# A change to a kernel

A Trainium2 kernel in Tile for eight cores. Each change is traced through the code before it is run; then its result is given, and at the end why.

## The inputs

From the reference program:

~~~python
D_MODEL = 1024
BATCH = 1
SEQ = 1024
DEPTH = 1
ATT_HEADS = 16
ATT_KV_HEADS = 2
ATT_HEAD_DIM = 64
ATT_WIDTH = ATT_HEADS * ATT_HEAD_DIM
KV_WIDTH = ATT_KV_HEADS * ATT_HEAD_DIM
WINDOW = 128
ATT_BLOCK = 128
REL_BUCKETS = 32
REL_MAX_DIST = 128
SG_GROUPS = 8
SG_CHUNK = 128
SG_WIDTH = 1024
SG_GROUP_DIM = SG_WIDTH // SG_GROUPS
SSM_WIDTH = 2 * D_MODEL
SSM_HEAD_DIM = 64
SSM_HEADS = SSM_WIDTH // SSM_HEAD_DIM
SSM_GROUPS = 4
SSM_STATE = 128
SSM_CONV = 4
SSM_CHUNK = 128
SSM_CONV_DIM = SSM_WIDTH + 2 * SSM_GROUPS * SSM_STATE
N_BRANCHES = 3
IN_SIZES = (ATT_WIDTH, KV_WIDTH, KV_WIDTH, ATT_WIDTH,
            SG_WIDTH, SG_WIDTH, SG_WIDTH,
            SSM_WIDTH, SSM_CONV_DIM, SSM_HEADS,
            N_BRANCHES * D_MODEL)
IN_COLS = sum(IN_SIZES)
EPS = 1e-6
kernel_name = "hybrid_swa_sgu_ssd_gated_merge"
_first_inputs = setup_float32
_narrow_inputs = setup_float32
~~~

The reference program's inputs, by name, type and shape, before any split over the cores:

~~~text
x: bfloat16 [1, 1024, 1024]
w_in: bfloat16 [1, 1024, 13600]
norm_pre: bfloat16 [1, 1024]
norm_post: bfloat16 [1, 1024]
rel_bias: bfloat16 [32, 16]
att_sinks: bfloat16 [1, 16]
sg_ln_g: bfloat16 [1, 1024]
sg_ln_b: bfloat16 [1, 1024]
sg_w: bfloat16 [1, 8, 128, 128]
sg_b: bfloat16 [1, 8, 128]
ssm_conv_w: bfloat16 [1, 4, 3072]
ssm_conv_b: bfloat16 [1, 3072]
ssm_dt_bias: bfloat16 [1, 32]
ssm_a_log: bfloat16 [1, 32]
ssm_d: bfloat16 [1, 32]
ssm_norm_g: bfloat16 [1, 2048]
w_br_att: bfloat16 [1, 1024, 1024]
w_br_sg: bfloat16 [1, 1024, 1024]
w_br_ssm: bfloat16 [1, 2048, 1024]
w_out: bfloat16 [1, 1024, 1024]
~~~

## The kernel

This version passes the check below.

~~~python
import math
import numpy as np
import ml_dtypes
import concourse.bass as bass
from concourse import mybir
from concourse.libnrt import PhysicalAddress, get_dma_mask_from_physical, logical_to_physical_core_id
from concourse.kernels.custom_comms.mesh import (
    tile_mesh_allgather_device,
    tile_mesh_alltoall_device,
)
BF = mybir.dt.bfloat16
F32 = mybir.dt.float32
ACT = mybir.ActivationFunctionType
OP = mybir.AluOpType
AX = mybir.AxisListType
EPS = 1e-6
GROUPS = [list(range(8))]
C_Q, C_K, C_V, C_ZA, C_U, C_VS, C_ZS, C_ZM, C_XBC, C_DT, C_G = (
    0, 1024, 1152, 1280, 2304, 3328, 4352, 5376, 7424, 10496, 10528)
C_XS, C_B, C_C = C_XBC, C_XBC + 2048, C_XBC + 2560
def input_shard_spec():
    m = ("core_a", "core_b", "hbm")
    return {
        "ssm_d": (None, m), "ssm_dt_bias": (None, m), "ssm_a_log": (None, m), "att_sinks": (None, m),
        "sg_ln_g": (None, m), "sg_ln_b": (None, m), "ssm_norm_g": (None, m), "rel_bias": (None, m),
        "x": (None, m, None),
        "sg_w": (None, m, None, None), "sg_b": (None, m, None),
    }
def _bf(a):
    return np.ascontiguousarray(np.asarray(a, dtype=np.float32)).astype(ml_dtypes.bfloat16)
def physical(logical, parity):
    return logical_to_physical_core_id(logical, parity, trn_type="TRN2")
def _bucket_table():
    dist = np.arange(128)
    d = np.maximum(dist, 1).astype(np.float32)
    large = 16 + (np.log(d / np.float32(16)) / np.float32(math.log(128 / 16)) * np.float32(16)).astype(np.int32)
    large = np.minimum(large, 31)
    return np.where(dist < 16, dist, large)
def kernel(tc, ins, outs):
    nc = tc.nc
    w_in = ins["w_in"][0]
    out = outs[0]
    V, S, P, T = nc.vector, nc.scalar, nc.gpsimd, nc.tensor
    i128 = np.arange(128)
    onehot = np.zeros((33, 384), np.float32)
    bk = _bucket_table()
    for i in range(384):
        dist = 255 - i
        if 0 <= dist < 128:
            onehot[bk[dist], i] = 1.0
        else:
            onehot[32, i] = -1e30
    consts = np.concatenate([
        np.eye(128),
        np.eye(128)[::-1],
        (i128[:, None] <= i128[None, :]),
        (i128[:, None] > i128[None, :]),
    ], axis=1).astype(np.float32)
    c_dram = nc.inline_tensor(_bf(consts), name="c_mats")
    oh_dram = nc.inline_tensor(_bf(onehot), name="c_onehot")
    from contextlib import ExitStack
    with ExitStack() as es:
        cp = es.enter_context(tc.sbuf_pool(name="const", bufs=1))
        wp = es.enter_context(tc.sbuf_pool(name="wts", bufs=1))
        ap_ = es.enter_context(tc.sbuf_pool(name="act", bufs=1))
        rp = es.enter_context(tc.sbuf_pool(name="rot", bufs=2))
        dp = es.enter_context(tc.tile_pool(name="dr", bufs=1, space=bass.MemoryType.DRAM))
        pp = es.enter_context(tc.psum_pool(name="pp", bufs=3))
        ps_ = es.enter_context(tc.psum_pool(name="ps", bufs=3))
        pt = es.enter_context(tc.psum_pool(name="pt", bufs=2))
        def PP():
            return pp.tile([128, 512], F32, name="ppt", tag="pp")
        def PS():
            return ps_.tile([128, 512], F32, name="pst", tag="ps")
        def PT():
            return pt.tile([128, 1024], BF, name="ptt", tag="pt")
        xres = cp.tile([128, 1024], BF, name="xres")
        nc.sync.dma_start(out=xres[:], in_=ins["x"][0])
        cm = cp.tile([128, 512], BF, name="cm")
        nc.scalar.dma_start(out=cm[:], in_=c_dram[:, :])
        ident, anti, LT, U = (cm[:, i * 128:(i + 1) * 128] for i in range(4))
        rows = cp.tile([26, 128], BF, name="rows")
        rows8 = cp.tile([8, 128], BF, name="rows8")
        nc.scalar.dma_start(out=rows8[:], in_=ins["norm_pre"][0].rearrange("(k p) -> k p", p=128))
        pid = nc.sync.partition_id()
        gp = nc.gpsimd.partition_id()
        nhalf = cp.tile([128, 8], F32, name="nhalf")
        V.memset(nhalf[:], -0.5)
        epst = cp.tile([128, 1], F32, name="epst")
        V.memset(epst[:], EPS)
        S.preload_act_table_set("natural_log_exp_and_others")
        mark = [None]
        def paced(dma):
            if mark[0] is not None:
                tc.add_manual_dep(dma.ins, mark[0].ins.name, mybir.DependencyInfo(mybir.DependencyClass.Sync, mybir.DependencyReason.DATA),
                                  reason="pace the weight loads")
            return dma
        def powh(a):
            P.tensor_tensor(a, a, nhalf[:, 0:a.shape[1]], OP.pow)
        w_e = wp.tile([128, 8, 1024], BF, name="w_e", tag="we")
        def eload(off, n, d):
            paced(nc.sync.dma_start(out=w_e[:, :, d:d + n], in_=w_in[:, bass.ds(off, n)].rearrange("(k p) c -> p k c", p=128)))
            return w_e[:, :, d:d + n]
        def wload(cols, n, name):
            t = wp.tile([128, 8, n], BF, name=name, tag=name)
            paced(nc.sync.dma_start(out=t[:], in_=w_in[:, bass.ds(cols, n)].rearrange("(k p) c -> p k c", p=128)))
            return t
        pgrp = (pid // 2) * 128
        w_sv = w_e[:, :, 512:644]
        w_kv = wp.tile([128, 8, 256], BF, name="w_kv", tag="w_k")
        nc.sync.dma_start(out=w_kv[:], in_=w_in[:, C_K:C_K + 256].rearrange("(k p) c -> p k c", p=128))
        w_q = wload(pid * 128 + C_Q, 128, "w_q")
        eload(pid * 128 + C_VS, 128, 512)
        rel = cp.tile([33, 2], BF, name="rel")
        V.memset(rel[:], 1.0)
        nc.gpsimd.dma_start(out=rel[0:32, :], in_=ins["rel_bias"][:, :])
        oh = cp.tile([33, 384], BF, name="oh")
        nc.gpsimd.dma_start(out=oh[:], in_=oh_dram[:, :])
        order = tc.manual_schedule(engines={mybir.EngineType.SP})
        es.enter_context(order)
        ptc = PT()
        T.transpose(ptc[:, 0:8], rows8[:], ident[0:8, 0:8])
        gpre = cp.tile([128, 8], F32, name="gpre")
        V.tensor_copy(gpre[:], ptc[:, 0:8])
        ones = cp.tile([128, 128], BF, name="ones")
        V.memset(ones[:], 1.0)
        bvec = cp.tile([2, 384], BF, name="bvec")
        bdr = dp.tile([2, 384], BF, name="bdr")
        bias = cp.tile([128, 2, 256], BF, name="bias")
        def u_bias():
            pb = PS()
            T.matmul(pb[0:2, 0:384], lhsT=rel[:], rhs=oh[:], start=True, stop=True)
            yield
            V.tensor_copy(bvec[:], pb[0:2, 0:384])
            nc.sync.dma_start(out=bdr[:, :], in_=bvec[:])
        W = {}
        gpost = cp.tile([128, 1024], BF, name="gpost")
        w_g = wp.tile([128, 8, 384], BF, name="w_g", tag="wg")
        wb = {}
        def load(nm, b=0):
            if nm == "dt":
                eload(pid * 4 + C_DT, 4, 640)
            elif nm == "B":
                W["B"] = eload(pgrp + C_B, 128, 0)
            elif nm == "C":
                W["C"] = eload(pgrp + C_C, 128, 128)
            elif nm == "xs":
                W["xs"] = eload(pid * 256 + C_XS, 256, 256)
            elif nm == "zm":
                W["zm"] = eload(pid * 256 + C_ZM, 256, 644)
            elif nm in ("za", "u", "zs"):
                W[nm] = wload(pid * 128 + {"za": C_ZA, "u": C_U, "zs": C_ZS}[nm], 128, "w_" + nm)
            elif nm == "bias":
                toep = bass.AP(bdr.tensor, bdr.offset, [[1, 128], [384, 2], [1, 256]])
                nc.sync.dma_start(out=bias[:], in_=toep)
            elif nm == "g":
                paced(nc.sync.dma_start(out=w_g[:, :, b * 128:(b + 1) * 128],
                                        in_=w_in[:, bass.ds(pid * 128 + C_G + 1024 * b, 128)].rearrange("(k p) c -> p k c", p=128)))
            elif nm == "gpost":
                paced(nc.sync.dma_start(out=gpost[:], in_=ins["norm_post"][:, :].to_broadcast([128, 1024])))
            else:
                kt, tg = {"w_br_att": (8, "watt"), "w_br_sg": (8, "xsg"), "w_br_ssm": (16, "wssm"), "w_out": (8, "we")}[nm]
                if nm not in wb:
                    wb[nm] = wp.tile([128, kt, 1024], BF, name=nm, tag=tg)
                for j in range(2 * b, 2 * b + 2):
                    paced(nc.sync.dma_start(out=wb[nm][:, j], in_=ins[nm][0, j * 128:(j + 1) * 128, :]))
        def ld(nm, b=0):
            load(nm, b)
            yield
        own = ap_.tile([128, 8, 128], BF, name="own", tag="F2")
        hp = [ap_.tile([128, 8, 4, 128], BF, name=f"hp{j}", tag=f"hp{j}") for j in range(2)]
        def hcol(k, h):
            return hp[k // 4][:, 4 * h:4 * h + 4, k % 4, :]
        def hrow(k, r):
            return hp[k // 4][:, r, k % 4, :]
        xn = rp.tile([128, 1024], BF, name="xn", tag="xn")
        ss = rp.tile([128, 1], F32, name="ss", tag="ss")
        S.activation(xn[:], xres[:], ACT.Square, accum_out=ss[:])
        rs = rp.tile([128, 1], F32, name="rs", tag="rs")
        S.activation(rs[:], ss[:], ACT.Ln, scale=1.0 / 1024, bias=epst[:])
        S.activation(rs[:], rs[:], ACT.Exp, scale=-0.5)
        V.tensor_scalar(xn[:], xres[:], rs[:], None, OP.mult)
        for j in range(2):
            tp = PT()
            for k in range(4):
                T.transpose(tp[:, k * 128:(k + 1) * 128], xn[:, 512 * j + k * 128:512 * j + (k + 1) * 128], ident)
            ks = slice(4 * j, 4 * j + 4)
            mark[0] = V.tensor_tensor(own[:, ks], tp[:, 0:512].rearrange("p (k s) -> p k s", k=4),
                            gpre[:, ks].unsqueeze(2).to_broadcast([128, 4, 128]), OP.mult)
        cw, cb = ins["ssm_conv_w"][0], ins["ssm_conv_b"]
        g256 = gp * 256
        ggrp = (gp // 2) * 128
        dtb = cp.tile([128, 8], BF, name="dtb")
        for t, off in enumerate((g256, g256 + 128, ggrp + 2048, ggrp + 2560)):
            nc.gpsimd.dma_start(out=rows[4 * t:4 * t + 4, :], in_=cw[:, bass.ds(off, 128)])
        nc.gpsimd.dma_start(out=rows[16:18, :], in_=cb[:, bass.ds(g256, 256)].rearrange("a (t c) -> (a t) c", t=2))
        nc.gpsimd.dma_start(out=rows[18:20, :], in_=cb[:, 2048:3072].rearrange("a (t c) -> (a t) c", t=2)[:, bass.ds(ggrp, 128)])
        nc.gpsimd.dma_start(out=dtb[:, 0:4], in_=ins["ssm_dt_bias"][:, :].to_broadcast([128, 4]))
        nc.gpsimd.dma_start(out=dtb[:, 4:8], in_=ins["ssm_a_log"][:, :].to_broadcast([128, 4]))
        pool_order = tc.manual_schedule(engines={mybir.EngineType.Pool, mybir.EngineType.SP})
        pool_order.__enter__()
        with tc.collective(replica_groups=GROUPS, shared_outs=[hp[0][:], hp[1][:]], sems=2) as cc:
            for j in range(2):
                cc.remote_dma_broadcast_einops(hp[j][:].rearrange("p r k s -> p r (k s)"), own[:, 4 * j:4 * j + 4].rearrange("p k s -> p (k s)"),
                                               remote_sem=cc.sems[j], repeat="R p f -> S p R f")
            for j in range(2):
                cc.wait_inc(cc.sems[j], 16, acquire=[hp[j][:]])
        for t in range(2):
            nc.gpsimd.dma_start(
                out=rows[20 + t:21 + t, :].rearrange("a (h e) -> a h e", e=64),
                in_=ins["ssm_d"][:, 2 * t:2 * t + 2].unsqueeze(2).to_broadcast([1, 2, 64]))
        nc.gpsimd.dma_start(out=rows[22:23, :], in_=ins["sg_ln_g"][:, :])
        nc.gpsimd.dma_start(out=rows[23:24, :], in_=ins["sg_ln_b"][:, :])
        nc.gpsimd.dma_start(out=rows[24:26, :], in_=ins["ssm_norm_g"][0].rearrange("(k p) -> k p", p=128))
        snk = cp.tile([128, 2], BF, name="snk")
        nc.gpsimd.dma_start(out=snk[:], in_=ins["att_sinks"][:, :].to_broadcast([128, 2]))
        sgw = cp.tile([128, 128], BF, name="sgw")
        nc.gpsimd.dma_start(out=sgw[:], in_=ins["sg_w"][0, 0])
        sgb = cp.tile([1, 128], BF, name="sgb")
        nc.gpsimd.dma_start(out=sgb[:], in_=ins["sg_b"][0])
        kvs = ap_.tile([128, 8, 192], BF, name="kvs", tag="C4", padded_shape=[128, 8, 258])
        kvr = ap_.tile([128, 8, 192], BF, name="kvr")
        wkd = ap_.tile([128, 8, 2, 128], BF, name="wkd", tag="B4")
        def u_kv():
            for g in range(2):
                V.tensor_copy(wkd[:, :, g, :].rearrange("p k (d c) -> p k d c", d=2),
                              w_kv[:, :, 64 * g:64 * g + 64].unsqueeze(2).to_broadcast([128, 8, 2, 64]))
            pk = PS()
            for g in range(2):
                for k in range(8):
                    T.matmul(pk[:, 128 * g:128 * g + 128], lhsT=wkd[:, k, g, :],
                             rhs=own[:, k, :], start=(k == 0), stop=(k == 7))
            for k in range(8):
                T.matmul(pk[:, 256:384], lhsT=own[:, k, :], rhs=w_kv[:, k, 128:256], start=(k == 0), stop=(k == 7))
            yield
            for g in range(2):
                V.tensor_copy(kvs[:, 4 * g:4 * g + 4, 0:128], pk[:, 128 * g:128 * g + 128].unsqueeze(1).to_broadcast([128, 4, 128]))
                S.activation(kvs[:, 4 * g:4 * g + 4, 128:192], pk[:, 256 + 64 * g:320 + 64 * g].unsqueeze(1).to_broadcast([128, 4, 64]), ACT.Copy, scale=0.5)
            tile_mesh_alltoall_device(tc, kvr[:], kvs[:], replica_groups=GROUPS)
        def u_q():
            ps = [PP(), PP()]
            for j in range(2):
                for h in range(2):
                    for k in range(4 * j, 4 * j + 4):
                        T.matmul(ps[h][:], lhsT=w_q[:, k, :], rhs=hcol(k, h), start=(k == 0), stop=(k == 7))
            yield
            for h in range(2):
                mark[0] = S.activation(qT[:, h * 512:(h + 1) * 512], ps[h][:], ACT.Copy, scale=0.125)
        cols = cp.tile([128, 26], F32, name="cols")
        cwh = cp.tile([128, 20], F32, name="cwh")
        def u_cols():
            ptc2 = PT()
            T.transpose(ptc2[:, 0:26], rows[:], ident[0:26, 0:26])
            yield
            V.tensor_copy(cols[:], ptc2[:, 0:26])
            V.tensor_scalar(cwh[:], cols[:, 0:20], 0.5, None, OP.mult)
        wT = cp.tile([128, 128], BF, name="wT")
        sgc = cp.tile([128, 128], F32, name="sgc")
        bsb = cp.tile([128, 128], F32, name="bsb")
        def u_sgc():
            pw = PT()
            T.transpose(pw[:, 0:128], sgw[:], ident)
            V.tensor_tensor(wT[:], pw[:, 0:128], LT, OP.mult)
            yield
            yield
            pc = PS()
            T.matmul(pc[:, 0:128], lhsT=ones[:], rhs=wT[:], start=True, stop=True)
            T.matmul(pc[:, 128:256], lhsT=ones[0:1, :], rhs=sgb[:], start=True, stop=True)
            V.tensor_copy(bsb[:], pc[:, 128:256])
            V.scalar_tensor_tensor(sgc[:], pc[:, 0:128], cols[:, 23:24], bsb[:], OP.mult, OP.add)
        def mmT(w, h):
            ps = PP()
            for k in range(8):
                T.matmul(ps[:], lhsT=w[:, k, :], rhs=hcol(k, h), start=(k == 0), stop=(k == 7))
            return ps
        def u_copy(w, dst, h, scale):
            ps = mmT(w(), h)
            yield
            mark[0] = S.activation(dst[:, h * 512:(h + 1) * 512], ps[:], ACT.Copy, scale=scale)
        def u_silu(w, dst, h):
            ps = mmT(w(), h)
            yield
            th = rp.tile([128, 512], BF, name="zth", tag="cth")
            S.activation(th[:], ps[:], ACT.Tanh, scale=0.5)
            mark[0] = V.scalar_tensor_tensor(dst[:, h * 512:(h + 1) * 512], th[:], 1.0, ps[:], OP.add, OP.mult)
        qT = ap_.tile([128, 1024], BF, name="qT", tag="A4", padded_shape=[128, 2048])
        vs = ap_.tile([128, 8, 128], BF, name="vs")
        dtr = ap_.tile([128, 8, 4], F32, name="dtr")
        st6 = ap_.tile([128, 8, 6], F32, name="st6")
        st = ap_.tile([128, 8, 2], F32, name="st")
        def u_sv(i):
            ps = PP()
            for k in range(8):
                T.matmul(ps[:, 0:132], lhsT=hrow(k, i), rhs=w_sv[:, k, :], start=(k == 0), stop=(k == 7))
            yield
            mark[0] = S.copy(vs[:, i, :], ps[:, 0:128])
            S.copy(dtr[:, i, :], ps[:, 128:132])
            V.bn_stats(st6[:, i, :], vs[:, i, :])
            V.bn_aggr(st[:, i, :], st6[:, i, :])
        stall = ap_.tile([128, 8, 16], F32, name="stall")
        def u_stats():
            tile_mesh_allgather_device(tc, stall[:], st[:].rearrange("p a b -> p (a b)"), "R p f -> S p R f", replica_groups=GROUPS)
            yield
        osb = ap_.tile([128, 16, 64], BF, name="osb")
        sk4 = cp.tile([128, 2, 2], F32, name="sk4")
        def u_att(m):
            if m == 0:
                V.tensor_copy(sk4[:], snk[:].unsqueeze(1).to_broadcast([128, 2, 2]))
            pl = [PS(), PS()]
            for h in range(2):
                T.matmul(pl[h][:], lhsT=anti, rhs=bias[:, h, :].unsqueeze(1).to_broadcast([128, 2, 256]), start=True, stop=False)
            for b in range(2):
                n = 2 * m + b
                for h in range(2):
                    hpt = slice(64 * h, 64 * h + 64)
                    j0 = 0 if n else 128
                    T.matmul(pl[h][:, 256 * b + j0:256 * b + 256], lhsT=qT[hpt, n * 128:(n + 1) * 128],
                             rhs=kvr[hpt, (n - 1 if n else 0):n + 1, 0:128], start=False, stop=(b == 1))
            yield
            mx = rp.tile([128, 2, 2], F32, name="mx", tag="mx")
            nm = rp.tile([128, 2, 2], F32, name="nm", tag="nm")
            es_ = rp.tile([128, 2, 2], F32, name="es", tag="es")
            sm = rp.tile([128, 2, 2], F32, name="sm", tag="sm")
            p_ = rp.tile([128, 2, 512], BF, name="p_", tag="raw")
            for h in range(2):
                if m:
                    V.tensor_reduce(mx[:, :, h], pl[h][:].rearrange("p (b j) -> p b j", b=2), AX.X, OP.max)
                else:
                    V.tensor_reduce(mx[:, 0:1, h], pl[h][:, 128:256], AX.X, OP.max)
                    V.tensor_reduce(mx[:, 1:2, h], pl[h][:, 256:512], AX.X, OP.max)
            V.tensor_tensor(mx[:], mx[:], sk4[:], OP.max)
            V.tensor_scalar(nm[:], mx[:], -1.0, None, OP.mult)
            V.tensor_tensor(es_[:], sk4[:], nm[:], OP.add)
            S.activation(es_[:], es_[:], ACT.Exp)
            for h in range(2):
                for b in range(2):
                    j0, j1 = 256 * b + (0 if m or b else 128), 256 * b + 256
                    S.activation(p_[:, h, j0:j1], pl[h][:, j0:j1], ACT.Exp, bias=nm[:, b, h:h + 1], accum_out=sm[:, b, h:h + 1])
            yield
            tp = PT()
            q0 = 0 if m else 1
            for h in range(2):
                for j in range(q0, 4):
                    T.transpose(tp[:, (h * 4 + j) * 128:(h * 4 + j + 1) * 128], p_[:, h, j * 128:(j + 1) * 128], ident)
            V.tensor_tensor(sm[:], sm[:], es_[:], OP.add)
            V.reciprocal(sm[:], sm[:])
            pT = rp.tile([128, 2, 512], BF, name="pT", tag="xn")
            tp3 = tp[:].rearrange("p (h j) -> p h j", h=2)
            V.tensor_copy(pT[:, :, q0 * 128:512], tp3[:, :, q0 * 128:512])
            yield
            po = PS()
            for b in range(2):
                for h in range(2):
                    n = 2 * m + b
                    js = [j for j in range(2) if n or j]
                    o0 = (2 * b + h) * 64
                    for j in js:
                        T.matmul(po[:, o0:o0 + 64], lhsT=pT[:, h, (2 * b + j) * 128:(2 * b + j + 1) * 128],
                                 rhs=kvr[:, n - 1 + j, 128:192], start=(j == js[0]), stop=(j == 1))
            V.tensor_tensor(osb[:, 4 * m:4 * m + 4, :], po[:, 0:256].rearrange("p (g d) -> p g d", g=4),
                            sm[:].rearrange("p b h -> p (b h)").unsqueeze(2).to_broadcast([128, 4, 64]), OP.mult)
        zaT = ap_.tile([128, 1024], BF, name="zaT", tag="raw0", padded_shape=[128, 1027])
        asend = wp.tile([128, 1024], BF, name="asend", tag="w_k", padded_shape=[128, 2048])
        arecv = ap_.tile([128, 8, 128], BF, name="arecv")
        def u_asend():
            tpo = PT()
            for n in range(8):
                T.transpose(tpo[:, n * 128:(n + 1) * 128], osb[:, 2 * n:2 * n + 2, :].rearrange("p h d -> p (h d)"), ident)
            yield
            for h in range(2):
                V.tensor_tensor(asend[:, h * 512:(h + 1) * 512], tpo[:, h * 512:(h + 1) * 512], zaT[:, h * 512:(h + 1) * 512], OP.mult)
            tile_mesh_alltoall_device(tc, arecv[:], asend[:].rearrange("p (r s) -> p r s", r=8), replica_groups=GROUPS)
        BT = ap_.tile([128, 1024], BF, name="BT", tag="E2")
        CT = ap_.tile([128, 1024], BF, name="CT", tag="F2")
        xTt = ap_.tile([128, 2, 1024], BF, name="xT", tag="D4")
        xT = [xTt[:, t] for t in range(2)]
        raws = []
        for t in range(4):
            raw = ap_.tile([128, 1027], BF, name=f"raw{t}", tag=f"raw{t}")
            V.memset(raw[:, 0:3], 0.0)
            raws.append(raw)
        def u_conv(b, h):
            w = (lambda: W["B"], lambda: W["C"], lambda: W["xs"][:, :, 0:128], lambda: W["xs"][:, :, 128:256])[b]()
            t, o, raw = (2, 3, 0, 1)[b], (BT[:], CT[:], xT[0], xT[1])[b], raws[b]
            b0 = 512 * h
            ps = mmT(w, h)
            yield
            S.copy(raw[:, 3 + b0:515 + b0], ps[:])
            acc = rp.tile([128, 512], F32, name="cacc", tag="cacc")
            mark[0] = S.activation(acc[:], ps[:], ACT.Identity, scale=cwh[:, 4 * t + 3:4 * t + 4], bias=cwh[:, 16 + t:17 + t])
            for j in range(3):
                V.scalar_tensor_tensor(acc[:], raw[:, j + b0:j + b0 + 512], cwh[:, 4 * t + j:4 * t + j + 1], acc[:], OP.mult, OP.add)
            yield
            th = rp.tile([128, 512], BF, name="cth", tag="cth")
            S.activation(th[:], acc[:], ACT.Tanh)
            V.scalar_tensor_tensor(o[:, b0:b0 + 512], th[:], 1.0, acc[:], OP.add, OP.mult)
        A = cp.tile([128, 4], F32, name="A")
        d1 = ap_.tile([128, 8, 4], F32, name="d1")
        dt = ap_.tile([128, 8, 4], F32, name="dt")
        adt = ap_.tile([128, 8, 4], F32, name="adt")
        ahl = ap_.tile([128, 2, 32], BF, name="ahl")
        alo = ap_.tile([128, 32], F32, name="alo")
        dec = ap_.tile([128, 3, 32], F32, name="dec")
        def u_dt():
            yield
            V.tensor_tensor(dtr[:], dtr[:], dtb[:, 0:4].unsqueeze(1).to_broadcast([128, 8, 4]), OP.add)
            V.scalar_tensor_tensor(d1[:], dtr[:], -1.0, dtr[:], OP.mult, OP.min)
            S.activation(d1[:], d1[:], ACT.Exp)
            S.activation(d1[:], d1[:], ACT.Ln, bias=1.0)
            S.activation(A[:], dtb[:, 4:8], ACT.Exp)
            yield
            V.scalar_tensor_tensor(dt[:], dtr[:], 0.0, d1[:], OP.max, OP.add)
            V.tensor_scalar(A[:], A[:], -1.0, None, OP.mult)
            V.tensor_tensor(adt[:], dt[:], A[:].unsqueeze(1).to_broadcast([128, 8, 4]), OP.mult)
            adf = adt[:].rearrange("p a b -> p (a b)")
            V.tensor_copy(ahl[:, 0, :], adf)
            V.tensor_tensor(alo[:], adf, ahl[:, 0, :], OP.subtract)
            V.tensor_copy(ahl[:, 1, :], alo[:])
            yield
            pa = PS()
            for i, l in enumerate((LT, U, ones[:])):
                for j in range(2):
                    T.matmul(pa[:, 32 * i:32 * i + 32], lhsT=l, rhs=ahl[:, j, :], start=(j == 0), stop=(j == 1))
            S.activation(dec[:].rearrange("p a b -> p (a b)"), pa[:, 0:96], ACT.Exp)
        def bc4(ap, n):
            return ap.unsqueeze(2).to_broadcast([128, 4, n])
        yTt = ap_.tile([128, 2, 1024], BF, name="yT", tag="A4")
        zmTt = ap_.tile([128, 2, 1024], BF, name="zmT", tag="B4")
        yT = [yTt[:, t] for t in range(2)]
        zmT = [zmTt[:, t] for t in range(2)]
        GT, HB, TP2 = {}, {}, {}
        yT_done = {}
        def mkG(c):
            G = rp.tile([128, 4, 128], BF, name="G", tag="G")
            P.tensor_tensor(G[:], bc4(ahl[:, 0, 4 * c:4 * c + 4], 128), LT.unsqueeze(1).to_broadcast([128, 4, 128]), OP.mult)
            GT[c] = G
        def u_ssd(c):
            sl = slice(c * 128, (c + 1) * 128)
            c4 = slice(4 * c, 4 * c + 4)
            if c == 0:
                mkG(0)
            pcb = PS()
            T.matmul(pcb[:, 0:128], lhsT=BT[:, sl], rhs=CT[:, sl], start=True, stop=True)
            tp = PT()
            for t, src in enumerate((xT[0], xT[1], BT)):
                T.transpose(tp[:, t * 128:(t + 1) * 128], src[:, sl], ident)
            G = GT[c]
            pseg = PS()
            T.matmul(pseg[:], lhsT=U, rhs=G[:].rearrange("p h l -> p (h l)"), start=True, stop=True)
            yield
            if c < 7:
                mkG(c + 1)
            cbm = rp.tile([128, 128], BF, name="cbm", tag="cbm")
            V.tensor_tensor(cbm[:], pcb[:, 0:128], LT, OP.mult)
            Bs = rp.tile([128, 128], BF, name="Bs", tag="Bs")
            S.copy(Bs[:], tp[:, 256:384])
            xdt = rp.tile([128, 256], BF, name="xdt", tag="xdt")
            xdd = rp.tile([128, 256], BF, name="xdd", tag="xdd")
            x4 = tp[:, 0:256].rearrange("p (h e) -> p h e", h=4)
            V.tensor_tensor(xdt[:].rearrange("p (h e) -> p h e", h=4), x4, bc4(dt[:, c, :], 64), OP.mult)
            P.tensor_tensor(xdd[:].rearrange("p (h e) -> p h e", h=4), xdt[:].rearrange("p (h e) -> p h e", h=4), bc4(dec[:, 1, c4], 64), OP.mult)
            E = rp.tile([128, 4, 128], BF, name="E", tag="E")
            S.activation(E[:].rearrange("p h l -> p (h l)"), pseg[:], ACT.Exp)
            M = rp.tile([128, 4, 128], BF, name="M", tag="M")
            V.tensor_tensor(M[:], E[:], cbm[:].unsqueeze(1).to_broadcast([128, 4, 128]), OP.mult)
            yield
            py = PS()
            for h in range(4):
                T.matmul(py[:, h * 64:(h + 1) * 64], lhsT=M[:, h, :], rhs=xdt[:, h * 64:(h + 1) * 64], start=True, stop=True)
            if c > 0:
                T.matmul(py[:, 256:512], lhsT=CT[:, sl], rhs=HB[c - 1][0][:], start=True, stop=True)
            if c < 7:
                pst = PS()
                T.matmul(pst[:, 0:256], lhsT=Bs[:], rhs=xdd[:], start=True, stop=True)
                Hn = rp.tile([128, 256], F32, name="H", tag="H")
                if c == 0:
                    V.tensor_copy(Hn[:], pst[:, 0:256])
                else:
                    V.tensor_tensor(Hn[:].rearrange("p (h e) -> p h e", h=4), HB[c - 1][1][:].rearrange("p (h e) -> p h e", h=4), bc4(dec[:, 2, c4], 64), OP.mult)
                    V.tensor_tensor(Hn[:], Hn[:], pst[:, 0:256], OP.add)
                Hb = rp.tile([128, 256], BF, name="Hb", tag="Hb")
                P.tensor_copy(Hb[:], Hn[:])
                HB[c] = (Hb, Hn)
            ysq = rp.tile([128, 256], BF, name="ysq", tag="ysq")
            if c > 0:
                yo = rp.tile([128, 256], F32, name="yo", tag="yo")
                V.tensor_tensor(yo[:].rearrange("p (h e) -> p h e", h=4), py[:, 256:512].rearrange("p (h e) -> p h e", h=4), bc4(dec[:, 0, c4], 64), OP.mult)
                V.tensor_tensor(ysq[:], yo[:], py[:, 0:256], OP.add)
            else:
                V.tensor_copy(ysq[:], py[:, 0:256])
            yield
            if c % 2 == 0:
                TP2[c // 2] = PT()
            tp2 = TP2[c // 2]
            for t in range(2):
                T.transpose(tp2[:, t * 256 + (c % 2) * 128: t * 256 + (c % 2 + 1) * 128], ysq[:, t * 128:(t + 1) * 128], ident)
            if c % 2 == 1:
                for t in range(2):
                    hs = slice((c // 2) * 256, (c // 2 + 1) * 256)
                    V.scalar_tensor_tensor(yT[t][:, hs], xT[t][:, hs], cols[:, 20 + t:21 + t], tp2[:, t * 256:(t + 1) * 256], OP.mult, OP.add)
        uT = ap_.tile([128, 1024], BF, name="uT", tag="raw3", padded_shape=[128, 1027])
        zsT = ap_.tile([128, 1024], BF, name="zsT", tag="raw2", padded_shape=[128, 1027])
        sm1 = ap_.tile([128, 8], F32, name="sm1")
        sm2 = ap_.tile([128, 8], F32, name="sm2")
        mu = ap_.tile([128, 8], F32, name="mu")
        dv = ap_.tile([128, 8, 8], F32, name="dv")
        nmr = ap_.tile([128, 8], F32, name="nmr")
        def u_lnstat():
            sv = stall[:].rearrange("p r (i t) -> p i t r", t=2)
            V.tensor_reduce(sm1[:], sv[:, :, 0, :], AX.X, OP.add)
            V.tensor_scalar(mu[:], sm1[:], 0.125, None, OP.mult)
            V.tensor_tensor(dv[:], sv[:, :, 0, :], mu[:].unsqueeze(2).to_broadcast([128, 8, 8]), OP.subtract)
            V.tensor_tensor(dv[:], dv[:], dv[:], OP.mult)
            V.tensor_tensor(dv[:], dv[:], sv[:, :, 1, :], OP.add)
            V.tensor_reduce(sm2[:], dv[:], AX.X, OP.add)
            V.tensor_scalar(sm2[:], sm2[:], 0.125, EPS, OP.mult, OP.add)
            powh(sm2[:])
            yield
            yield
            V.scalar_tensor_tensor(nmr[:], mu[:], -1.0, sm2[:], OP.mult, OP.mult)
        gsend = wp.tile([128, 1024], BF, name="gsend", tag="w_q")
        grecv = ap_.tile([128, 8, 128], BF, name="grecv")
        def u_sg(q):
            if q == 0:
                V.tensor_tensor(uT[:], uT[:], zsT[:], OP.mult)
            vn = rp.tile([128, 4, 128], BF, name="vn", tag="sgt")
            for c in range(4):
                V.tensor_scalar(vn[:, c, :], vs[:, 4 * q + c, :], sm2[:, 4 * q + c:4 * q + c + 1], nmr[:, 4 * q + c:4 * q + c + 1], OP.mult, OP.add)
            yield
            yield
            pg = PS()
            for c in range(4):
                T.matmul(pg[:, c * 128:(c + 1) * 128], lhsT=vn[:, c, :], rhs=wT[:], start=True, stop=True)
            tmp = rp.tile([128, 4, 128], BF, name="sgt", tag="sgt")
            V.scalar_tensor_tensor(tmp[:], pg[:].rearrange("p (c t) -> p c t", c=4), cols[:, 22:23], sgc[:].unsqueeze(1).to_broadcast([128, 4, 128]), OP.mult, OP.add)
            V.tensor_tensor(gsend[:, q * 512:(q + 1) * 512], tmp[:].rearrange("p c t -> p (c t)"), uT[:, q * 512:(q + 1) * 512], OP.mult)
            if q == 1:
                tile_mesh_alltoall_device(tc, grecv[:], gsend[:].rearrange("p (r s) -> p r s", r=8), replica_groups=GROUPS)
        gts = ap_.tile([128, 8, 384], BF, name="gts")
        gtr = wp.tile([128, 8, 384], BF, name="gtr", tag="wg")
        def u_gate(i):
            ps = PP()
            for k in range(8):
                T.matmul(ps[:, 0:384], lhsT=hrow(k, i), rhs=w_g[:, k, :], start=(k == 0), stop=(k == 7))
            yield
            mark[0] = S.activation(gts[:, i, :], ps[:, 0:384], ACT.Tanh, scale=0.5)
            if i == 7:
                tile_mesh_alltoall_device(tc, gtr[:], gts[:], replica_groups=GROUPS)
        ysend = ap_.tile([128, 8, 258], BF, name="ysend", tag="C4")
        yrecv = ap_.tile([128, 8, 258], BF, name="yrecv")
        def u_ysend(h):
            hs = slice(256 * h, 256 * h + 256)
            rsl = slice(2 * h, 2 * h + 2)
            yq = rp.tile([128, 2, 256], BF, name="yq", tag="cth")
            for t in range(2):
                V.tensor_tensor(yT[t][:, hs], yT[t][:, hs], zmT[t][:, hs], OP.mult)
                S.activation(yq[:, t, :], yT[t][:, hs], ACT.Square)
                V.tensor_scalar(ysend[:, rsl, 128 * t:128 * t + 128], yT[t][:, hs].rearrange("p (r s) -> p r s", r=2),
                                cols[:, 24 + t:25 + t], None, OP.mult)
            yield
            pss = PS()
            for r in range(2):
                for t in range(2):
                    T.matmul(pss[:, r:r + 1], lhsT=yq[:, t, r * 128:(r + 1) * 128], rhs=ones[:, 0:1], start=(t == 0), stop=(t == 1))
            V.tensor_copy(ysend[:, rsl, 256:257], pss[:, 0:2].unsqueeze(2))
            V.tensor_tensor(ysend[:, rsl, 257:258], pss[:, 0:2].unsqueeze(2), ysend[:, rsl, 256:257], OP.subtract)
            if h == 3:
                tile_mesh_alltoall_device(tc, yrecv[:], ysend[:], replica_groups=GROUPS)
        gv = gtr[:].rearrange("p r (b f) -> p b r f", b=3)
        rg = ap_.tile([128, 4], F32, name="rg")
        mg = ap_.tile([128, 2, 512], F32, name="mg", tag="D4")
        mb = ap_.tile([128, 2, 512], BF, name="mb", tag="E2")
        def g4(b, h):
            return gv[:, b, 4 * h:4 * h + 4, :]
        def r4(ap):
            return ap.rearrange("p (r f) -> p r f", r=4)
        def u_merge(b, h):
            src, w = ((arecv, "w_br_att"), (grecv, "w_br_sg"))[b]
            ps = PP()
            for k in range(8):
                T.matmul(ps[:], lhsT=src[:, k, :], rhs=wb[w][:, k, h * 512:(h + 1) * 512], start=(k == 0), stop=(k == 7))
            yield
            if b == 0:
                V.scalar_tensor_tensor(r4(mg[:, h]), g4(b, h), 1.0, r4(ps[:]), OP.add, OP.mult)
            else:
                tmpm = rp.tile([128, 512], F32, name="tmpm", tag="cacc")
                V.scalar_tensor_tensor(r4(tmpm[:]), g4(b, h), 1.0, r4(ps[:]), OP.add, OP.mult)
                V.tensor_tensor(mg[:, h], tmpm[:], mg[:, h], OP.add)
        def u_rg():
            V.tensor_reduce(rg[:], yrecv[:, :, 256:258].rearrange("p (g j) o -> p g j o", j=2), AX.XY, OP.add)
            V.tensor_scalar(rg[:], rg[:], 1.0 / 512, 4 * EPS, OP.mult, OP.add)
            powh(rg[:])
            yield
        macc = {}
        def u_mssm(h, g):
            ps = PP()
            for k in range(4):
                T.matmul(ps[:], lhsT=yrecv[:, 2 * g + k // 2, 128 * (k % 2):128 * (k % 2) + 128],
                         rhs=wb["w_br_ssm"][:, 4 * g + k, h * 512:(h + 1) * 512], start=(k == 0), stop=(k == 3))
            yield
            if g == 0:
                macc[h] = rp.tile([128, 512], F32, name="macc", tag="cacc")
            acc = macc[h]
            if g == 0:
                V.tensor_scalar(acc[:], ps[:], rg[:, 0:1], None, OP.mult)
            else:
                V.scalar_tensor_tensor(acc[:], ps[:], rg[:, g:g + 1], acc[:], OP.mult, OP.add)
            if g == 3:
                V.scalar_tensor_tensor(r4(acc[:]), g4(2, h), 1.0, r4(acc[:]), OP.add, OP.mult)
                V.tensor_tensor(mb[:, h], acc[:], mg[:, h], OP.add)
        mT = wp.tile([128, 8, 128], BF, name="mT", tag="w_u")
        po2 = []
        ss2 = ap_.tile([128, 2], F32, name="ss2")
        def u_mT(h):
            yield
            tpm = PT()
            for k in range(4):
                T.transpose(tpm[:, k * 128:(k + 1) * 128], mb[:, h, k * 128:(k + 1) * 128], ident)
            S.copy(mT[:, 4 * h:4 * h + 4, :].rearrange("p k s -> p (k s)"), tpm[:, 0:512])
        def u_out():
            for h in range(2):
                po2.append(PP())
            for kh in range(2):
                for h in range(2):
                    for k in range(4 * kh, 4 * kh + 4):
                        T.matmul(po2[h][:], lhsT=mT[:, k, :], rhs=wb["w_out"][:, k, h * 512:(h + 1) * 512], start=(k == 0), stop=(k == 7))
            for h in range(2):
                sq2 = rp.tile([128, 512], BF, name="sq2", tag="sgt")
                S.activation(sq2[:], po2[h][:], ACT.Square, accum_out=ss2[:, h:h + 1])
                if h == 0:
                    V.tensor_scalar(ss2[:, 0:1], ss2[:, 0:1], 1.0 / 1024, 4 * EPS, OP.mult, OP.add)
            yield
        active = []
        def run(*units):
            for g in units:
                next(g, None)
                active.append(g)
                for a in list(active):
                    if next(a, STOP) is STOP:
                        active.remove(a)
        def flush():
            while active:
                for a in list(active):
                    if next(a, STOP) is STOP:
                        active.remove(a)
        STOP = object()
        wq = lambda: w_q
        za, zm = (lambda: W["za"]), [lambda t=t: W["zm"][:, :, 128 * t:128 * t + 128] for t in range(2)]
        run(u_bias(), u_kv())
        pool_order.__exit__(None, None, None)
        run(ld("dt"), ld("B"), ld("C"), ld("bias"), ld("xs"), u_q(),
            u_sv(0), u_sv(1), ld("zm"), u_sv(2), u_sv(3), u_sv(4), ld("za"), u_sv(5), u_sv(6), ld("u"), u_sv(7),
            u_stats(), u_dt(), u_cols(), ld("zs"), u_conv(0, 0), ld("g", 0),
            u_att(0), ld("g", 1), u_conv(0, 1), ld("g", 2), u_silu(zm[0], zmT[0], 0), ld("gpost"), u_conv(1, 0), ld("w_br_att", 0),
            u_att(1), u_conv(1, 1), ld("w_br_att", 1), u_silu(zm[0], zmT[0], 1), ld("w_br_att", 2), u_conv(2, 0), ld("w_br_att", 3),
            u_att(2), u_conv(2, 1), ld("w_br_sg", 0), u_silu(zm[1], zmT[1], 0), ld("w_br_sg", 1), u_conv(3, 0), ld("w_br_sg", 2),
            u_att(3), u_conv(3, 1), ld("w_br_sg", 3), u_silu(zm[1], zmT[1], 1), ld("w_br_ssm", 0), u_silu(za, zaT, 0), ld("w_br_ssm", 1),
            u_silu(za, zaT, 1), ld("w_br_ssm", 2), u_asend(), u_lnstat(), u_sgc())
        run(u_ssd(0), u_copy(lambda: W["u"], uT, 0, 0.5), ld("w_br_ssm", 3), u_ssd(1), u_copy(lambda: W["u"], uT, 1, 0.5), ld("w_br_ssm", 4),
            u_silu(lambda: W["zs"], zsT, 0), ld("w_br_ssm", 5), u_ssd(2), u_silu(lambda: W["zs"], zsT, 1), ld("w_br_ssm", 6), u_gate(0),
            ld("w_br_ssm", 7), u_ssd(3), u_sg(0), u_sg(1), u_gate(1), ld("w_out", 0), u_ysend(0), u_ssd(4), u_gate(2), ld("w_out", 1), u_gate(3), ld("w_out", 2),
            u_ssd(5), u_gate(4), ld("w_out", 3), u_gate(5), u_ysend(1), u_ssd(6), u_gate(6), u_gate(7), u_ssd(7), u_ysend(2),
            u_merge(0, 0), u_merge(0, 1), u_ysend(3), u_merge(1, 0), u_merge(1, 1), u_rg())
        S.preload_act_table_set("natural_log_exp_and_others")
        run(*[u_mssm(0, g) for g in range(4)], u_mssm(1, 0), u_mT(0), *[u_mssm(1, g) for g in range(1, 4)], u_mT(1))
        flush()
        run(u_out())
        flush()
        rs2 = ap_.tile([128, 1], F32, name="rs2")
        S.activation(rs2[:], ss2[:, 1:2], ACT.Ln, scale=1.0 / 1024, bias=ss2[:, 0:1])
        S.activation(rs2[:], rs2[:], ACT.Exp, scale=-0.5)
        osend = wp.tile([128, 1024], BF, name="osend", tag="w_za")
        NQ = 4
        QW = 1024 // NQ
        orecv = [ap_.tile([128, NQ // 2, 8, QW], BF, name=f"orecv{h}", tag=f"hp{h}") for h in range(2)]
        oq = [orecv[q // (NQ // 2)][:, q % (NQ // 2)] for q in range(NQ)]
        for q in range(NQ):
            hs = slice(q * QW, (q + 1) * QW)
            t2 = rp.tile([128, QW], F32, name="t2", tag="cacc", padded_shape=[128, 512])
            V.scalar_tensor_tensor(t2[:], po2[q // (NQ // 2)][:, (q % (NQ // 2)) * QW:(q % (NQ // 2) + 1) * QW], rs2[:], gpost[:, hs], OP.mult, OP.mult)
            V.tensor_tensor(osend[:, hs], t2[:], xres[:, hs], OP.add)
        with tc.collective(replica_groups=GROUPS, shared_outs=[orecv[0][:], orecv[1][:]], sems=NQ) as cc:
            for arm in tc.SwitchCoreId([mybir.EngineType.Pool], n=256):
                par, first = arm.node_id_4 % 2, arm.logical - arm.logical % 8
                root = physical(first, par)
                dst = PhysicalAddress.from_phys(root)
                for q in range(NQ):
                    cc.remote_dma(oq[q][:, arm.logical % 8], osend[:, q * QW:(q + 1) * QW], remote_sem=cc.sems[q],
                                  pid=dst.pnc, routing_id=dst.rid, dma_engine_mask=get_dma_mask_from_physical(arm.pa.phys, root))
                if arm.logical % 8 == 0:
                    total = sum(bin(get_dma_mask_from_physical(physical(first + r, par), root)).count("1") for r in range(8))
                    for q in range(NQ):
                        cc.wait_inc(cc.sems[q], total, acquire=[oq[q]])
        with tc.If(pid == 0):
            for q in range(NQ):
                nc.sync.dma_start(out=out[0, :, q * QW:(q + 1) * QW].rearrange("(r p) f -> p r f", p=128), in_=oq[q])
~~~

## The check

Each version is built for the chip and then run in the instruction-level simulator with its race detector on. The run must end, and the outputs must be finite and agree with the reference within bounds. A version can fail by a data race, a semaphore race, a deadlock, NaN or inf, wrong values, a read of memory that it has not written, or a refusal by the build. The simulator fills memory that was never written with NaN and refuses most reads of bytes that still belong to an earlier tile. Tile gives a tile its slot at its first write; tiles of one tag take their slots in the order in which the code first writes them, while other ready work may be reordered; a deadlock over slots is found when the kernel is built.

## Change 1, to the kernel above

~~~diff
--- before.py
+++ after.py
@@ -283,7 +283,7 @@
             th = rp.tile([128, 512], BF, name="zth", tag="cth")
             S.activation(th[:], ps[:], ACT.Tanh, scale=0.5)
             mark[0] = V.scalar_tensor_tensor(dst[:, h * 512:(h + 1) * 512], th[:], 1.0, ps[:], OP.add, OP.mult)
-        qT = ap_.tile([128, 1024], BF, name="qT", tag="A4", padded_shape=[128, 2048])
+        qT = ap_.tile([128, 1024], BF, name="qT", tag="gts", padded_shape=[128, 3072])
         vs = ap_.tile([128, 8, 128], BF, name="vs")
         dtr = ap_.tile([128, 8, 4], F32, name="dtr")
         st6 = ap_.tile([128, 8, 6], F32, name="st6")
@@ -536,7 +536,7 @@
             V.tensor_tensor(gsend[:, q * 512:(q + 1) * 512], tmp[:].rearrange("p c t -> p (c t)"), uT[:, q * 512:(q + 1) * 512], OP.mult)
             if q == 1:
                 tile_mesh_alltoall_device(tc, grecv[:], gsend[:].rearrange("p (r s) -> p r s", r=8), replica_groups=GROUPS)
-        gts = ap_.tile([128, 8, 384], BF, name="gts")
+        gts = ap_.tile([128, 8, 384], BF, name="gts", tag="gts")
         gtr = wp.tile([128, 8, 384], BF, name="gtr", tag="wg")
         def u_gate(i):
             ps = PP()
@@ -648,6 +648,7 @@
         za, zm = (lambda: W["za"]), [lambda t=t: W["zm"][:, :, 128 * t:128 * t + 128] for t in range(2)]
         run(u_bias(), u_kv())
         pool_order.__exit__(None, None, None)
+        zs, uu = (lambda: W["zs"]), (lambda: W["u"])
         run(ld("dt"), ld("B"), ld("C"), ld("bias"), ld("xs"), u_q(),
             u_sv(0), u_sv(1), ld("zm"), u_sv(2), u_sv(3), u_sv(4), ld("za"), u_sv(5), u_sv(6), ld("u"), u_sv(7),
             u_stats(), u_dt(), u_cols(), ld("zs"), u_conv(0, 0), ld("g", 0),
@@ -655,42 +656,40 @@
             u_att(1), u_conv(1, 1), ld("w_br_att", 1), u_silu(zm[0], zmT[0], 1), ld("w_br_att", 2), u_conv(2, 0), ld("w_br_att", 3),
             u_att(2), u_conv(2, 1), ld("w_br_sg", 0), u_silu(zm[1], zmT[1], 0), ld("w_br_sg", 1), u_conv(3, 0), ld("w_br_sg", 2),
             u_att(3), u_conv(3, 1), ld("w_br_sg", 3), u_silu(zm[1], zmT[1], 1), ld("w_br_ssm", 0), u_silu(za, zaT, 0), ld("w_br_ssm", 1),
-            u_silu(za, zaT, 1), ld("w_br_ssm", 2), u_asend(), u_lnstat(), u_sgc())
-        run(u_ssd(0), u_copy(lambda: W["u"], uT, 0, 0.5), ld("w_br_ssm", 3), u_ssd(1), u_copy(lambda: W["u"], uT, 1, 0.5), ld("w_br_ssm", 4),
-            u_silu(lambda: W["zs"], zsT, 0), ld("w_br_ssm", 5), u_ssd(2), u_silu(lambda: W["zs"], zsT, 1), ld("w_br_ssm", 6), u_gate(0),
-            ld("w_br_ssm", 7), u_ssd(3), u_sg(0), u_sg(1), u_gate(1), ld("w_out", 0), u_ysend(0), u_ssd(4), u_gate(2), ld("w_out", 1), u_gate(3), ld("w_out", 2),
-            u_ssd(5), u_gate(4), ld("w_out", 3), u_gate(5), u_ysend(1), u_ssd(6), u_gate(6), u_gate(7), u_ssd(7), u_ysend(2),
-            u_merge(0, 0), u_merge(0, 1), u_ysend(3), u_merge(1, 0), u_merge(1, 1), u_rg())
-        S.preload_act_table_set("natural_log_exp_and_others")
+            u_lnstat(), u_ssd(0), u_silu(za, zaT, 1), ld("w_br_ssm", 2), u_sgc(), u_ssd(1), u_asend(), u_copy(uu, uT, 0, 0.5), ld("w_br_ssm", 3),
+            u_ssd(2), u_copy(uu, uT, 1, 0.5), ld("w_br_ssm", 4), u_ssd(3), u_silu(zs, zsT, 0), ld("w_br_ssm", 5),
+            u_ssd(4), u_silu(zs, zsT, 1), ld("w_br_ssm", 6), ld("w_br_ssm", 7), u_ysend(0), u_ssd(5), u_sg(0), u_sg(1), u_gate(0), ld("w_out", 0), ld("w_out", 1),
+            u_ssd(6), u_ysend(1), u_gate(1), ld("w_out", 2), ld("w_out", 3), u_ssd(7), u_ysend(2), u_gate(2), u_gate(3), u_ysend(3),
+            u_gate(4), u_gate(5), u_gate(6), u_gate(7),
+            u_merge(0, 0), u_merge(0, 1), u_merge(1, 0), u_merge(1, 1), u_rg())
         run(*[u_mssm(0, g) for g in range(4)], u_mssm(1, 0), u_mT(0), *[u_mssm(1, g) for g in range(1, 4)], u_mT(1))
         flush()
         run(u_out())
         flush()
         rs2 = ap_.tile([128, 1], F32, name="rs2")
-        S.activation(rs2[:], ss2[:, 1:2], ACT.Ln, scale=1.0 / 1024, bias=ss2[:, 0:1])
-        S.activation(rs2[:], rs2[:], ACT.Exp, scale=-0.5)
+        V.scalar_tensor_tensor(rs2[:], ss2[:, 1:2], 1.0 / 1024, ss2[:, 0:1], OP.mult, OP.add)
+        powh(rs2[:])
         osend = wp.tile([128, 1024], BF, name="osend", tag="w_za")
         NQ = 4
         QW = 1024 // NQ
         orecv = [ap_.tile([128, NQ // 2, 8, QW], BF, name=f"orecv{h}", tag=f"hp{h}") for h in range(2)]
         oq = [orecv[q // (NQ // 2)][:, q % (NQ // 2)] for q in range(NQ)]
-        for q in range(NQ):
-            hs = slice(q * QW, (q + 1) * QW)
-            t2 = rp.tile([128, QW], F32, name="t2", tag="cacc", padded_shape=[128, 512])
-            V.scalar_tensor_tensor(t2[:], po2[q // (NQ // 2)][:, (q % (NQ // 2)) * QW:(q % (NQ // 2) + 1) * QW], rs2[:], gpost[:, hs], OP.mult, OP.mult)
-            V.tensor_tensor(osend[:, hs], t2[:], xres[:, hs], OP.add)
+        with tc.manual_schedule(engines={mybir.EngineType.DVE}):
+            for q in range(NQ):
+                hs = slice(q * QW, (q + 1) * QW)
+                t2 = rp.tile([128, QW], F32, name="t2", tag="cacc", padded_shape=[128, 512])
+                V.scalar_tensor_tensor(t2[:], po2[q // (NQ // 2)][:, (q % (NQ // 2)) * QW:(q % (NQ // 2) + 1) * QW], rs2[:], gpost[:, hs], OP.mult, OP.mult)
+                V.tensor_tensor(osend[:, hs], t2[:], xres[:, hs], OP.add)
         with tc.collective(replica_groups=GROUPS, shared_outs=[orecv[0][:], orecv[1][:]], sems=NQ) as cc:
-            for arm in tc.SwitchCoreId([mybir.EngineType.Pool], n=256):
-                par, first = arm.node_id_4 % 2, arm.logical - arm.logical % 8
-                root = physical(first, par)
-                dst = PhysicalAddress.from_phys(root)
-                for q in range(NQ):
+            for q in range(NQ):
+                for arm in tc.SwitchCoreId([mybir.EngineType.Pool], n=256):
+                    par, first = arm.node_id_4 % 2, arm.logical - arm.logical % 8
+                    root = physical(first, par)
+                    dst = PhysicalAddress.from_phys(root)
                     cc.remote_dma(oq[q][:, arm.logical % 8], osend[:, q * QW:(q + 1) * QW], remote_sem=cc.sems[q],
                                   pid=dst.pnc, routing_id=dst.rid, dma_engine_mask=get_dma_mask_from_physical(arm.pa.phys, root))
-                if arm.logical % 8 == 0:
-                    total = sum(bin(get_dma_mask_from_physical(physical(first + r, par), root)).count("1") for r in range(8))
-                    for q in range(NQ):
+                    if arm.logical % 8 == 0:
+                        total = sum(bin(get_dma_mask_from_physical(physical(first + r, par), root)).count("1") for r in range(8))
                         cc.wait_inc(cc.sems[q], total, acquire=[oq[q]])
-        with tc.If(pid == 0):
-            for q in range(NQ):
-                nc.sync.dma_start(out=out[0, :, q * QW:(q + 1) * QW].rearrange("(r p) f -> p r f", p=128), in_=oq[q])
+                with tc.If(pid == 0):
+                    nc.sync.dma_start(out=out[0, :, q * QW:(q + 1) * QW].rearrange("(r p) f -> p r f", p=128), in_=oq[q])
~~~

### Trace

1. Hunks in order.
   - qT moves from tag "A4" to tag "gts", padded to 3072 bf16. yTt is now alone in "A4".
   - gts names tag "gts" explicitly.
   - The lambdas zs and uu are defined before the unit lists.
   - The unit lists are merged and reordered: ssd starts before asend, the gates come late, and ysend(3) precedes gate(7). PS, PP, PT and the rot tags are touched.
   - The second `S.preload_act_table_set` is gone.
   - rs2 comes from a DVE op plus `powh` on Pool.
   - The osend loop sits in a DVE manual schedule.
   - The last collective runs per quarter q: a switch, one remote_dma, a wait on core 0, and an `If` with the output DMA, all inside the collective.

2. Space. qT's pad is 3072 × 2 = 6144 B and gts is 8 × 384 × 2 = 6144 B. "A4" keeps yTt at 2 × 1024 × 2 = 4096 B, equal to the former padded qT. The total is unchanged.

3. Does gts overwrite a live qT? qT is written in u_q and last read by the logits matmuls of u_att(3), `lhsT=qT[hpt, n * 128:(n + 1) * 128]`. gts is first written in u_gate(0), traced well after. With one slot, the gts write waits for qT's release, whose readers are those matmuls, and none of them needs a gate. In return yT may be written as soon as ssd(1) needs it. No cycle arises.

4. The runner: `next(g, None)` gives segment 1, then each active unit advances once, including the new one. So a unit does segments 1 and 2 in its own slot, segment 3 in the next and segment 4 in the one after.
   - ssd(0): segments 1 and 2 in its slot, 3 at silu(za,1), 4 at ld("w_br_ssm", 2).
   - conv(3,1) finishes its third segment at ld("w_br_sg", 3), before ssd(0), so BT, CT and xT all have writers traced first.
   - dec, dt and ahl come from u_dt, far earlier.

5. GT, HB and TP2 keys. ssd(0) makes GT[1] in segment 2, and ssd(1) comes four slots later. HB[0] exists after silu(za,1), and ssd(1) reads it in segment 3. TP2[0] is made at ld("w_br_ssm", 2), and ssd(1) uses it in segment 4 at the u_copy slot. Middle case: ssd(4) and ssd(5) are five slots apart, so HB[4] and TP2[2] exist. Last: ssd(7) runs segments 1 and 2 in its own slot, 3 at ysend(2) and 4 at gate(2).

6. Is yT ready for each ysend? ysend(h) reads columns 256h..256h+255, written by segment 4 of ssd(2h+1). ysend(0) follows ssd(1), ysend(1) follows ssd(3) and ysend(2) follows ssd(5), each by many slots. ysend(3) needs ssd(7), whose segment 4 is traced at gate(2). ysend(3) stands after gate(3), so the writer precedes it by two slots.

7. PT with 2 slots. First writes run tp of ssd(0), TP2[0], pw, tp of ssd(1), tpo, and TP2[0] stays open until ssd(1) segment 4. Can the other slot stall? pw frees after wT, tp after Bs and xdt, tpo after the asend multiply. That multiply needs zaT, whose second half is written in silu(za,1), traced before. None of these readers needs TP2[0] or a later PT tile, so tp, pw and tpo can pass through the second slot.

8. PS with 3 slots. Around ssd(1) the order is pcb, pseg, pc, py, pst. pcb frees at cbm, pseg at E, pc after sgc; py needs M, built from the first two. No reader of an earlier tile needs a later one. In sg the "sgt" order is vn0, vn1, tmp0, tmp1. tmp0 waits for vn0, freed by pg's matmuls, and tmp1 waits for vn1 or tmp0. That drains.

9. Other moved reads.
   - u_sg(0) multiplies uT by zsT after u_copy 0/1 and silu zs 0/1.
   - sgc is written in the ssd(1) slot and nmr just after lnstat, both before sg.
   - asend transposes osb, complete since att(3).
   - mg takes "D4" after xTt's last read in ssd(7).
   - gate(7)'s second segment issues the gtr exchange before merge reads g4, and gtr waits for the w_g readers.
   - ysend(3) now exchanges before the gates do. Every core runs the same order, so matching is not split.

10. Could in-order SP loads cycle with mark? ssm pairs 0..7 and w_out 0..3 are each loaded once. w_out reuses "we", whose readers (sv, conv, zm) are all traced earlier. Each mark is an instruction traced before its DMA, fed only by earlier loads. u, zs and g were loaded near the start.

11. Final norm. rs2 = ss2[1]/1024 + ss2[0], where ss2[0] already holds sum/1024 + 4·EPS, then power −0.5 against nhalf[:, 0:1]. The old Ln/Exp pair computed the same. Operands are SBUF fp32 [128, 1], and Pool touches no PSUM, which the Trainium skill's PSUM page forbids it. The activations remaining need no explicit preload for legality, since that page set's ScalarE text places the load in the compiler.

12. The DVE block: each t2 is written then read in code order, with two "cacc" slots. Earlier macc readers precede it on DVE, so no in-order wait looks forward.

13. The last collective, q = 0: each core sends quarter 0 into `oq[0][:, rank]`, and core 0 waits for sems[0] to reach the mask total. Could core 0's wait before its own q = 1 send hang? Other cores send q = 0 without waiting on core 0's later quarters, and core 0 has already sent its own. q = 2 and q = 3 repeat with separate semaphores, each waited once, so no increment for one quarter can satisfy another.

14. Does the output DMA race with later quarters? It reads oq[q] after `acquire=[oq[q]]`. The next remote writes land in oq[q+1]; each quarter is 8 × 256 × 2 = 4096 B, disjoint. The remaining question is whether an `If` reading a shared output is accepted inside the collective. The deciding builder lines are not printed; the printed acquire gives the read its order.

15. Forecast. No ordering, slot, space or value fault follows from the printed lines. The riskiest access is the SP read of oq[q] inside the open collective, closed by `cc.wait_inc(cc.sems[q], total, acquire=[oq[q]])`. The reuse of qT's slot by gts is closed by tile release. A pass is expected, with residual risk in how the builder treats the interleaved switches and `If` blocks.

Verdict before the run: it passes the check (chance of passing: 76 in 100).

### Result

The version passed the check.

## Why change 1 passed

A near version deadlocked:

~~~text
concourse.bass_interp.DeadlockException: Deadlock detected!
Tile yT_245 (needed by I-786, InstTensorScalarPtr from kernel.py::500) is waiting for a slot of tag 'A4' of pool 'act' (bufs=1); all of that tag's slots are held by qT_216.
Tile G_1130 (needed by I-1131, InstTensorTensor from kernel.py::435) is waiting for a slot of tag 'G' (without tag= or offset=, a tile's tag is its name) of pool 'rot' (bufs=2); all of that tag's slots are held by G_1059, G_922.
Tile ptt_916 (needed by I-917, InstMatmult from kernel.py::446) is waiting for a slot of tag 'pt' of pool 'pt' (bufs=2); all of that tag's slots are held by ptt_708, ptt_894.
[cut]
~~~

From that version to this one:

~~~diff
--- before.py
+++ after.py
@@ -284,5 +284,5 @@
             S.activation(th[:], ps[:], ACT.Tanh, scale=0.5)
             mark[0] = V.scalar_tensor_tensor(dst[:, h * 512:(h + 1) * 512], th[:], 1.0, ps[:], OP.add, OP.mult)
-        qT = ap_.tile([128, 1024], BF, name="qT", tag="A4", padded_shape=[128, 2048])
+        qT = ap_.tile([128, 1024], BF, name="qT", tag="gts", padded_shape=[128, 3072])
         vs = ap_.tile([128, 8, 128], BF, name="vs")
         dtr = ap_.tile([128, 8, 4], F32, name="dtr")
@@ -537,5 +537,5 @@
             if q == 1:
                 tile_mesh_alltoall_device(tc, grecv[:], gsend[:].rearrange("p (r s) -> p r s", r=8), replica_groups=GROUPS)
-        gts = ap_.tile([128, 8, 384], BF, name="gts")
+        gts = ap_.tile([128, 8, 384], BF, name="gts", tag="gts")
         gtr = wp.tile([128, 8, 384], BF, name="gtr", tag="wg")
         def u_gate(i):
@@ -652,13 +652,14 @@
         run(ld("dt"), ld("B"), ld("C"), ld("bias"), ld("xs"), u_q(),
             u_sv(0), u_sv(1), ld("zm"), u_sv(2), u_sv(3), u_sv(4), ld("za"), u_sv(5), u_sv(6), ld("u"), u_sv(7),
-            u_stats(), u_dt(), u_cols(), ld("zs"), u_conv(0, 0), ld("g", 0), u_conv(1, 0), ld("g", 1), u_att(0), u_conv(2, 0), ld("g", 2),
-            u_silu(zm[0], zmT[0], 0), u_conv(3, 0), ld("gpost"), u_att(1), ld("w_br_att", 0), u_ssd(0), u_conv(0, 1), ld("w_br_att", 1),
-            u_silu(zm[1], zmT[1], 0), ld("w_br_att", 2), u_ssd(1), u_conv(1, 1), ld("w_br_att", 3), u_att(2), u_ssd(2), u_conv(2, 1), ld("w_br_sg", 0),
-            u_silu(zm[0], zmT[0], 1), ld("w_br_sg", 1), u_ssd(3), u_conv(3, 1), ld("w_br_sg", 2), u_silu(zm[1], zmT[1], 1), ld("w_br_sg", 3),
-            u_att(3), u_ysend(0), u_ssd(4), u_silu(za, zaT, 0), ld("w_br_ssm", 0), u_silu(za, zaT, 1), ld("w_br_ssm", 1), u_ssd(5), u_ysend(1), u_asend(),
-            u_copy(uu, uT, 0, 0.5), ld("w_br_ssm", 2), u_ssd(6), u_lnstat(), u_copy(uu, uT, 1, 0.5), ld("w_br_ssm", 3), u_ssd(7), u_ysend(2), u_sgc(),
-            u_silu(zs, zsT, 0), ld("w_br_ssm", 4), u_silu(zs, zsT, 1), ld("w_br_ssm", 5), u_ysend(3), u_sg(0), u_sg(1),
-            u_gate(0), ld("w_br_ssm", 6), u_gate(1), ld("w_br_ssm", 7), u_gate(2), ld("w_out", 0), u_gate(3), ld("w_out", 1), u_gate(4),
-            ld("w_out", 2), u_gate(5), ld("w_out", 3), u_gate(6), u_gate(7),
+            u_stats(), u_dt(), u_cols(), ld("zs"), u_conv(0, 0), ld("g", 0),
+            u_att(0), ld("g", 1), u_conv(0, 1), ld("g", 2), u_silu(zm[0], zmT[0], 0), ld("gpost"), u_conv(1, 0), ld("w_br_att", 0),
+            u_att(1), u_conv(1, 1), ld("w_br_att", 1), u_silu(zm[0], zmT[0], 1), ld("w_br_att", 2), u_conv(2, 0), ld("w_br_att", 3),
+            u_att(2), u_conv(2, 1), ld("w_br_sg", 0), u_silu(zm[1], zmT[1], 0), ld("w_br_sg", 1), u_conv(3, 0), ld("w_br_sg", 2),
+            u_att(3), u_conv(3, 1), ld("w_br_sg", 3), u_silu(zm[1], zmT[1], 1), ld("w_br_ssm", 0), u_silu(za, zaT, 0), ld("w_br_ssm", 1),
+            u_lnstat(), u_ssd(0), u_silu(za, zaT, 1), ld("w_br_ssm", 2), u_sgc(), u_ssd(1), u_asend(), u_copy(uu, uT, 0, 0.5), ld("w_br_ssm", 3),
+            u_ssd(2), u_copy(uu, uT, 1, 0.5), ld("w_br_ssm", 4), u_ssd(3), u_silu(zs, zsT, 0), ld("w_br_ssm", 5),
+            u_ssd(4), u_silu(zs, zsT, 1), ld("w_br_ssm", 6), ld("w_br_ssm", 7), u_ysend(0), u_ssd(5), u_sg(0), u_sg(1), u_gate(0), ld("w_out", 0), ld("w_out", 1),
+            u_ssd(6), u_ysend(1), u_gate(1), ld("w_out", 2), ld("w_out", 3), u_ssd(7), u_ysend(2), u_gate(2), u_gate(3), u_ysend(3),
+            u_gate(4), u_gate(5), u_gate(6), u_gate(7),
             u_merge(0, 0), u_merge(0, 1), u_merge(1, 0), u_merge(1, 1), u_rg())
         run(*[u_mssm(0, g) for g in range(4)], u_mssm(1, 0), u_mT(0), *[u_mssm(1, g) for g in range(1, 4)], u_mT(1))
~~~

The easiest place to break was the slot that `qT` holds. `yTt` is first written in the fourth segment of `u_ssd(1)`; a tile of the same tag must wait until the logits matmuls of `u_att(3)` have read `qT`.

The near version kept `tag="A4"` for `qT` and put `u_ssd(0)` to `u_ssd(3)` ahead of `u_att(3)`. Its message says it: `yT_245` waits for tag 'A4', "held by qT_216". `ptt_708` is likely `TP2[0]`, freed only by that same yT write; then `ptt_916` and `G_1130` stand behind it, and the logits matmuls of `u_att(3)`, which would free `qT`, need ps slots. Those come in code order after the `py` of `u_ssd(3)`, which needs `xdt` and so that unit's `tp`, which waits for a pt slot (likely; the message is cut).

Here `tag="gts", padded_shape=[128, 3072]` leaves `yTt` alone in 'A4'. The tile that now waits for `qT` is `gts`, first written by `u_gate(0)`, after every `u_att`. The unit list also places `u_att(3)` before `u_ssd(0)`, so either edit alone should remove the printed wait (not run separately). The rule, one slot and first writes in code order, comes from the message and the check's text.

On a chip. No chip run of this version is shown, and a pass in the simulator leaves that open.

The trace in hindsight. The forecast was right. Step 3 decided it: `gts` waits on `qT`, whose readers need no gate; steps 5, 7 and 8 recount correctly. Step 13 is false in "core 0 waits for sems[0] to reach the mask total" and "core 0's wait before its own q = 1 send". `cc.wait_inc` executes nothing by default and holds no engine; core 0's later reads and writes of `oq[q]`, here the output DMA, wait for the count. Its "each waited once" is likewise a count declared once. The no-hang finding stands. Step 14 named that DMA's protection correctly, but left open whether the builder takes the `If` inside the collective; the result settles that for the build and the simulator only. Step 10's load counts hold.

To carry over. When units are interleaved so that a later stage starts before an earlier one ends, list for each bufs=1 tag the old tile's last reader and the new tile's first writer in traced order, and check that no slot needed by that reader waits on that writer.
